# Gated delta-rule and gated linear-attention layers with squared-ReLU MLPs

A Trainium2 kernel in Tile, and a series of changes to it. Each change is traced through the code, then its result is given.

The kernel runs attention-like layers and MLPs over 512 tokens of width 1024; projections such as `proj_cm` take three matmuls on F32R high and low halves per 128-row block (`mm3`). In `gdn`, eight heads are written as generators `rows`, `solve`, `recur` and `finish`, with `project` as a further stream; `Weave` interleaves them at their `yield` statements. A pair such as `"op", h` waits for a mark in `done`, while a pair of numbers hands `Weave` times. Tile orders every other access by the tiles it touches, and `c.in_order(mybir.EngineType.PE)` fixes TensorE to the traced order. PSUM is shared as `ch=2, pj=3, tp=1, ac=2`, and the heads' k, q, v and z rows, except the last head's z row, rotate through three `sil` slots.

## The inputs

The reference program's inputs, by name, type and shape:

~~~text
x: float32 [1, 512, 1024]
a_w_in: float32 [1, 1024, 4128]
a_conv: float32 [1, 5, 3072]
a_alog: float32 [1, 2, 8]
a_dt_bias: float32 [1, 2, 8]
a_norm_g: float32 [1, 128]
a_w_out: float32 [1, 1024, 1024]
b_w_in: float32 [1, 1024, 3104]
b_gate_w2: float32 [1, 2, 16, 512]
b_gate_b: float32 [1, 2, 512]
b_norm_g: float32 [1, 256]
b_w_out: float32 [1, 1024, 1024]
ln1_g: float32 [2, 1024]
ln1_b: float32 [2, 1024]
mlp_w1: float32 [2, 1024, 4096]
mlp_w2: float32 [2, 4096, 1024]
ln2_g: float32 [2, 1024]
ln2_b: float32 [2, 1024]
~~~

## The kernel

This version passes the check below. Parts that the changes do not touch are left out, as marked.

~~~python
import contextlib
import math
import numpy as np
import concourse.bass as bass
from concourse import mybir
from concourse.masks import make_identity
F32 = mybir.dt.float32
F32R = mybir.dt.float32r
BF16 = mybir.dt.bfloat16
F16 = mybir.dt.float16
AF = mybir.ActivationFunctionType
ALU = mybir.AluOpType
AX = mybir.AxisListType
PSUM = bass.MemoryType.PSUM
P = 128
S = 512
D = 1024
KT = D // P
NT = S // P
FF = 4096
ALPHA = 4.0 ** 0.25
LN_EPS = 1e-5
RMS_EPS = 1e-6
class Ctx:
    def __init__(self, tc, nc, pools):
        self.tc, self.nc = tc, nc
        self.const, self.big, self.wst, self.whl, self.small = pools
        nc_ = nc
        self.ident = self.const.tile([P, P], F32, name="ident")
        make_identity(nc_, self.ident[:, :])
        self.xth = self.xtl = self.xt = None
        self.dma_i = 0
        nc.scalar.preload_act_table_set("natural_log_exp_and_others")
    def dma(self, out, in_):
        self.dma_i += 1
        eng = self.nc.sync
        eng.dma_start(out, in_)
    def exp_ln_after(self, ins):
        with self.tc.issue_after(ins.ins):
            self.nc.scalar.preload_act_table_set("natural_log_exp_and_others")
    @contextlib.contextmanager
    def in_order(self, engine):
# ... lines 43 to 47 left out
        for i in list(traced[start:]):
            if i.engine == engine:
                if prev is not None:
                    self.tc.add_manual_dep(
# ... lines 52 to 55 left out
    def banks(self, **bufs):
        with contextlib.ExitStack() as es:
            self.psum = {tag: es.enter_context(self.tc.tile_pool(name="ps" + tag, bufs=n, space=PSUM))
                         for tag, n in bufs.items()}
            yield
    def bank(self, shape, dt, name, tag):
        return self.psum[tag].tile(list(shape), dt, name=name, tag=tag)
    def split(self, src, shape, pool=None):
        nc = self.nc
        if pool is None:
            hi = self.whl.tile(shape, F32R, name="wh", tag="wh")
            lo = self.whl.tile(shape, F32R, name="wl", tag="wl")
        else:
            pool, hi, lo, bufs = pool
            hi = pool.tile(shape, F32R, name=hi, tag=hi, bufs=bufs)
            lo = pool.tile(shape, F32R, name=lo, tag=lo, bufs=bufs)
# ... lines 72 to 74 left out
    def wcols(self, w, c0, n=P, pool=None):
        st = self.wst.tile([P, KT, n], F32, name="wst", tag="wst")
        self.dma(st, w[:, c0:c0 + n].rearrange("(k p) n -> p k n", p=P))
        return self.split(st, [P, KT, n], pool)
    def wrows(self, w, r0, c0, pool=None):
        st = self.wst.tile([P, 2, 512], F32, name="wst", tag="wst")
        self.dma(st, w[r0:r0 + 2 * P, c0:c0 + 512].rearrange("(k p) n -> p k n", p=P))
        return self.split(st, [P, 2, 512], pool)
    def mm3(self, ps, ah, al, bh, bl, start, stop, **kw):
        mm = self.nc.tensor.matmul
        mm(ps, ah, bh, start=start, stop=False, **kw)
        mm(ps, ah, bl, start=False, stop=False, **kw)
        mm(ps, al, bh, start=False, stop=stop, **kw)
    def proj_cm(self, w, c0, tag, n=P, name="pj"):
        wh, wl = self.wcols(w, c0, n)
        ps = self.bank([P, S], F32, name=name, tag=tag)
        for k in range(KT):
            self.mm3(ps[:n, :], wh[:, k, :], wl[:, k, :], self.xth[:, k, :], self.xtl[:, k, :],
                     k == 0, k == KT - 1)
        return ps
# ... lines 95 to 104 left out
    def new_x(self):
        self.xth = self.big.tile([P, KT, S], F32R, name="xth", tag="xth")
        self.xtl = self.big.tile([P, KT, S], F32R, name="xtl", tag="xtl")
# ... lines 108 to 119 left out
    def rsqrt(self, out, x, n, scale, eps):
        nc = self.nc
        v = self.small.tile([P, n], F32, name="rsv", tag="rsv")
        y = self.small.tile([P, n], F32, name="rsy", tag="rsy")
        t = self.small.tile([P, n], F32, name="rst", tag="rst")
# ... lines 125 to 131 left out
    def load_ln(self, g, b, tile):
        out = []
        for i in range(4):
            t = tile(i)
            src = (g, b)[i // 2]
            self.nc.gpsimd.dma_start(t, src[512 * (i % 2):512 * (i % 2) + 512].partition_broadcast(P))
            out.append(t)
        return out
    def layernorm(self, z, out, par, last=False):
        nc = self.nc
        st = self.small.tile([P, 2, 6], F32, name="bst", tag="bst")
        mv = self.small.tile([P, 2], F32, name="bmv", tag="bmv")
        rstd = self.small.tile([P, 1], F32, name="rstd", tag="rstd")
# ... lines 145 to 156 left out
    def new_xt(self):
        self.xt = [self.big.tile([P, D], F32, name=f"xt{t}", tag=f"xt{t}") for t in range(NT)]
    def xh(self, t):
        return [self.xt[t][:, 0:512], self.xt[t][:, 512:1024]]
    def out_part(self, w, ks, lhs, z, tag, hf):
        nc = self.nc
        ws = [self.wrows(w, k * P, hf * 512) for k in ks[::2]]
# ... lines 164 to 171 left out
    def out_pieces(self, w, ks, lhs, z, tag, halves=(0, 1), piece=2):
        for hf in halves:
            ws = [self.wrows(w, k * P, hf * 512) for k in ks[::2]]
            for t in range(NT):
                ps = self.bank([P, 512], F32, name="oa", tag=tag)
                sl = slice(t * P, (t + 1) * P)
                for i, k in enumerate(ks):
                    ah, al = lhs(k, sl)
                    wh, wl = ws[i // 2]
                    self.mm3(ps, ah, al, wh[:, i % 2, :], wl[:, i % 2, :], i == 0, i == len(ks) - 1)
                    if i == len(ks) - 1:
                        self.nc.vector.scalar_tensor_tensor(z[t][hf], z[t][hf], ALPHA, ps, ALU.mult, ALU.add)
                    if i % piece == piece - 1:
                        yield 0.68 * piece, 0.0
# ... lines 186 to 202 left out
def mlp(c, w1, w2, g, b, out=None, extra=None):
    tc, nc = c.tc, c.nc
    V, A, T = nc.vector, nc.scalar, nc.tensor
    G = 4
    GF = FF // G // P
    HF = GF // 2
    HT = S // 2
    with c.banks(pj=2, X=2, Y=2, Z=2), tc.tile_pool(name="mlp", bufs=2) as pool:
        par = c.load_ln(g, b, lambda i: pool.tile([P, 512], F32, name=f"ln{i}", bufs=1))
# ... lines 212 to 214 left out
        RING = {"ah": ("ah", "al", 2), "w2": ("w2h", "w2l", 3), "raw": ("w2r", "w2r", 10)}
        def ring(name):
            return (pool, *RING[name])
        def act(ps, h):
            A.activation(h, ps, AF.Relu)
            A.activation(h, h, AF.Square)
        def raw():
            return pool.tile([P, 2, 512], F32, name="w2r", tag="w2r", bufs=10)
        def load(gi, i, j):
            for q in range(2):
                blocks[i, j, q] = t = raw()
                r = (gi * GF + i * HF + 2 * q) * P
                c.dma(t, w2[r:r + 2 * P, 512 * j:512 * j + 512].rearrange("(k p) n -> p k n", p=P))
# ... lines 228 to 236 left out
        def plus(a, b):
            for q in range(2):
                nc.gpsimd.dma_start(blocks[a + (q,)], blocks[b + (q,)], accum_op=ALU.add)
        def new_h():
            return [pool.tile([P, HF, S], F32, name="h", tag="h", bufs=3) for _ in range(2)]
        def feature(gi, f, h):
            act(c.proj_cm(w1, (gi * GF + f) * P, "pj"), h[f // HF][:, f % HF, :])
        def pair(src, where="ah"):
            return c.split(src, [P, HF, HT], pool=ring(where))
        def add(t, hf, ps, op=ALU.add):
            xs = c.xh(t)[hf]
            if (t, hf) not in touched:
                touched.add((t, hf))
                V.scalar_tensor_tensor(xs, xs, ALPHA, ps, ALU.mult, op)
            else:
                V.tensor_tensor(xs, xs, ps, op)
        def quarters(h):
            return [h[j][:, :, HT * i:HT * i + HT] for i in range(2) for j in range(2)]
        def second(gi, h, a, nxt):
            a11, a12, a21, a22 = quarters(h)
            def banks(tag):
                return [c.bank([P, 512], F32, name="p" + tag, tag=tag) for _ in range(2)]
            def product(bk, a, i, new, by_tile=False):
                if i not in parts:
                    split(i)
# ... lines 262 to 269 left out
            def fetch(i, j):
                if gi + 2 < G:
                    load(gi + 1, i, j)
            X, Y = banks("X"), banks("Y")
# ... lines 274 to 278 left out
            Z = banks("Z")
            product(Z, pair(a12), 2, True)
            s1 = pool.tile([P, HF, HT], F32, name="s1", tag="s1", bufs=1)
# ... lines 282 to 297 left out
            def seventh():
                product(X, pair(a21), 7, False)
                fetch(0, 1)
                for j in range(2):
                    add(2 + j, 1, X[j], ALU.subtract)
                    add(2 + j, 0, X[j])
            def third():
                product(Y, pair(a12), 3, False)
                fetch(1, 1)
                for j in range(2):
                    add(j, 1, Y[j], ALU.subtract)
# ... lines 309 to 312 left out
            W = banks("Z")
# ... lines 314 to 354 left out
        if extra:
            extra(lambda: pool.tile([P, P], F32, name="tmp", tag="tmp", bufs=2))
# ... lines 357 to 360 left out
            def nxt():
                f = next(todo)
                feature(gi + 1, f, nh)
                if f == 6 and more:
                    split(1)
                    nxt.a = pair(quarters(nh)[0])
# ... lines 367 to 369 left out
def load_x(c, x, tags):
    c.new_xt()
    c.new_x()
    for t in range(NT):
        c.dma(c.xt[t], x[t * P:(t + 1) * P, :])
    for t in range(NT):
        last = c.xpose(t, c.xt[t], tags)
    return last
def sel_masks(c, pool, tmp):
# ... lines 379 to 381 left out
    for w in (1, 2, 4, 8, 16, 32, 64, 128):
# ... lines 383 to 390 left out
        if w != 2:
            m = pool.tile([P, P], mybir.dt.uint8, name=f"mu{w}", tag=f"mu{w}", bufs=1)
# ... lines 393 to 399 left out
B_H, B_DV = 4, 256
class GlaConst:
    def __init__(self, c, pool, gate_b, norm_g, tmp):
        nc = c.nc
        self.masks = sel_masks(c, pool, tmp)
        self.gb = pool.tile([P, 2, B_H], F32, name="gb", bufs=1)
        nc.gpsimd.dma_start(self.gb, gate_b.rearrange("n (h p) -> p n h", p=P), allow_slow_non_contiguous=True)
        self.ngb = pool.tile([P, 2, B_H], F32, name="ngb", bufs=1)
        nc.gpsimd.tensor_scalar(self.ngb, self.gb, -1.0, None, ALU.mult)
        self.gcol = pool.tile([P, B_DV // P], F32, name="gcol", bufs=1)
        nc.gpsimd.dma_start(self.gcol, norm_g.rearrange("(i p) -> p i", p=P), allow_slow_non_contiguous=True)
def gla(c, gc, w_in, gate_w2, w_out, ln_g, ln_b):
    tc, nc = c.tc, c.nc
    H = B_H
    with c.banks(ac=2, tp=2, pj=4), tc.tile_pool(name="gla", bufs=2) as pool:
        oth = pool.tile([P, KT, S], F32R, name="oth", tag="oth", bufs=1)
        otl = pool.tile([P, KT, S], F32R, name="otl", tag="otl", bufs=1)
        gst = c.wst.tile([P, KT, 48], F32, name="gst", tag="wst")
# ... lines 418 to 425 left out
        glh = pool.tile([48, S], F32R, name="glh", tag="glh", bufs=1)
        gll = pool.tile([48, S], F32R, name="gll", tag="gll", bufs=1)
        nc.scalar.copy(glh, gps[:48, :])
        nc.vector.tensor_tensor(gll, gps[:48, :], glh.bitcast(F32), ALU.subtract)
        w2f = c.wst.tile([48, S], F32, name="w2f", tag="wst")
# ... lines 431 to 433 left out
        w2h = pool.tile([48, S], F32R, name="w2h", tag="w2h", bufs=1)
        w2l = pool.tile([48, S], F32R, name="w2l", tag="w2l", bufs=1)
        nc.scalar.copy(w2h, w2f)
        nc.vector.tensor_tensor(w2l, w2f, w2h.bitcast(F32), ALU.subtract)
        par = c.load_ln(ln_g, ln_b, lambda i: pool.tile([P, 512], F32, name=f"ln{i}", bufs=1))
# ... lines 439 to 447 left out
            def stream():
                for h in range(H):
                    yield from heads[h].vr()
                    yield from heads[h + 1].qk() if h + 1 < H else c.out_pieces(w_out, early, lhs, z, "pj")
            work = stream()
            def behind(n):
                for _ in range(n):
                    next(work, None)
# ... lines 456 to 475 left out
class GlaHead:
    def __init__(self, c, pool, h, w_in, consts, masks, oth, otl):
        self.c, self.pool, self.h, self.w_in = c, pool, h, w_in
        self.consts, self.masks, self.oth, self.otl = consts, masks, oth, otl
    def t2(self, name, bufs=2):
        return self.pool.tile([P, S], F32, name=name, tag=name, bufs=bufs)
    def gates(self, d):
        c, h = self.c, self.h
        V, A = c.nc.vector, c.nc.scalar
        glh, gll, w2h, w2l, gb, ngb, _ = self.consts
        if d == 0:
            self.F = self.pool.tile([P, 2, S], F32, name="F", tag="F", bufs=2)
# ... lines 488 to 498 left out
    def qk(self, ps=None):
        c, h = self.c, self.h
        A = c.nc.scalar
# ... lines 502 to 514 left out
    def keep(self, i, t, ps):
        if i == 0:
            self.c.nc.scalar.mul(t, ps, float(P) ** -0.5)
        else:
            self.c.nc.scalar.copy(t, ps)
    def vr(self):
        c, h, pool = self.c, self.h, self.pool
        A = c.nc.scalar
        v0 = 2 * B_H * P + h * B_DV
        r0 = v0 + B_H * B_DV
        self.v = pool.tile([P, NT, B_DV], F32, name="v", tag="v", bufs=2)
        self.sr = pool.tile([P, NT, B_DV], F32, name="sr", tag="sr", bufs=2)
        ps = None
        for q in range(KT // 2):
            st = c.wst.tile([P, 2, 2 * B_DV], F32, name="wst", tag="wst")
# ... lines 530 to 546 left out
    def levels(self):
        c, pool, q, k = self.c, self.pool, self.q, self.k
        V, A, T = c.nc.vector, c.nc.scalar, c.nc.tensor
        t2 = self.t2
        F = self.F
        self.E = E = pool.tile([P, 2, S], F32, name="E", tag="E", bufs=1)
        c.nc.gpsimd.memset(E, 1.0)
        self.sc = sc = pool.tile([P, NT, P], F32, name="sc", tag="sc", bufs=2)
        def blk(t, s):
            return t.rearrange("p (b two s) -> p b two s", two=2, s=s)
        def diag(t, s):
            a = t[:, 0, :]
            return bass.AP(a.tensor, a.offset, [list(a.ap[0]), [2 * s, S // (2 * s)], [S + s, 2], [1, s]])
        def score(kh, qh):
            ps = c.bank([P, NT, P], F32, name="scp", tag="ac")
            for n in range(NT):
                sl = slice(n * P, (n + 1) * P)
                T.matmul(ps[:, n, :], kh[:, sl], qh[:, sl], start=True, stop=True)
            return ps
        def bm(s):
            return self.masks[s].unsqueeze(1).to_broadcast([P, NT, P])
# ... lines 568 to 579 left out
            def bc(i, half, idx):
                return blk(F[:, i, :], s)[:, :, half, idx:idx + 1].to_broadcast([P, nb, s])
# ... lines 582 to 595 left out
    def states(self, behind, level):
        c, pool, q, k, v, sc = self.c, self.pool, self.q, self.k, self.v, self.sc
        V, A, T = c.nc.vector, c.nc.scalar, c.nc.tensor
        t2 = self.t2
        F, E = self.F, self.E
# ... lines 601 to 610 left out
        for d in range(2):
# ... lines 612 to 615 left out
            o = pool.tile([P, NT, P], F32, name=f"kdt{d}", tag=f"kdt{d}", bufs=1)
# ... lines 617 to 620 left out
        for i in range(NT - 1):
            for d in range(2):
# ... lines 623 to 625 left out
                ps = c.bank([P, B_DV], F32, name="stp", tag=("ac", "tp")[d])
                T.matmul(ps, kt[d][:, n, :], v[:, n, :], start=True, stop=True)
                nw = pool.tile([P, B_DV], F32, name=f"st{d}", tag=f"st{d}", bufs=3)
                if cur[d] is None:
# ... lines 630 to 634 left out
        self.ss = c.small.tile([P, NT], F32, name="ss", tag="ss")
        self.ob = {}
        for n in (1, 2, 0, 3):
# ... lines 638 to 641 left out
            ops = c.bank([P, B_DV], F32, name="op", tag=("ac", "tp")[n % 2])
            mm = [(sc[:, n, :], v[:, n, :])] + [(qd[d][:, sl], states[d][n]) for d in range(2) if n in states[d]]
            for i, (l, r) in enumerate(mm):
                T.matmul(ops, l, r, start=i == 0, stop=i == len(mm) - 1)
            o = pool.tile([P, B_DV], F32, name="o", tag="o", bufs=4)
            A.copy(o, ops)
            sq = pool.tile([P, B_DV], F32, name="sq", tag="sq", bufs=1)
            A.activation(sq, o, AF.Square, accum_out=self.ss[:, n:n + 1])
            self.ob[n] = o
    def norm(self):
        c, h = self.c, self.h
        V, A, T = c.nc.vector, c.nc.scalar, c.nc.tensor
        gcol = self.consts[-1]
        rs = c.small.tile([P, NT], F32, name="rs", tag="rs")
# ... lines 656 to 664 left out
            A.mul(hi, ps, gcol[:, i:i + 1])
            V.scalar_tensor_tensor(lo, ps, gcol[:, i:i + 1], hi.bitcast(F32), ALU.mult, ALU.subtract)
A_H = 8
NEG = -1e30
class Weave:
    def __init__(self, done):
        self.done, self.t = done, 0.0
        self.ready, self.wants = {}, {}
# ... lines 673 to 708 left out
class GdnConst:
    def __init__(self, c, pool, w_in, a_log, dt_bias, conv_w, norm_g, behind):
        self.c, self.pool = c, pool
        nc = c.nc
        G, V = nc.gpsimd, nc.vector
        self.cum = [pool.tile([P, P], F32, name=f"cum{d}", tag="vn", bufs=9) for d in range(2)]
        for d in range(2):
            self.tri(self.cum[d], d, False, 1.0, 0.0)
        self.ones = pool.tile([P, P], F32, name="ones", tag="vn", bufs=9)
        V.memset(self.ones, 1.0)
        self.pz = {}
        for s in (4, 8, 16, 32, 64):
            self.pz[s] = pool.tile([P, 2 * NT, P], F16, name=f"pz{s}", bufs=1)
            V.memset(self.pz[s], 0.0)
        self.gates(w_in, a_log, dt_bias, behind)
        cw = pool.tile([120, P], F32, name="cw0", tag="cf", bufs=2)
        nc.scalar.dma_start(cw, conv_w.rearrange("k (t p) -> (k t) p", p=P))
        ps = c.bank([P, P], F32, name="cwp", tag="ch")
        nc.tensor.transpose(ps[:, :120], cw, c.ident[:120, :120])
        self.cw = pool.tile([P, 5, 24], F32, name="cw", bufs=1)
        V.tensor_copy(self.cw, ps[:, :120].rearrange("p (k t) -> p k t", k=5))
        self.ng = pool.tile([P, 1], F32, name="ng", bufs=1)
        nc.scalar.dma_start(self.ng, norm_g.unsqueeze(1), allow_slow_non_contiguous=True)
        self.masks()
    def tri(self, t, d, strict, keep, drop):
        G = self.c.nc.gpsimd
        G.memset(t, keep)
        G.affine_select(out=t, in_=t, compare_op=ALU.is_gt if strict else ALU.is_ge, fill=drop, base=0,
                        pattern=[[1 - 2 * d, P]], channel_multiplier=2 * d - 1)
    def masks(self):
        c, pool = self.c, self.pool
        G = c.nc.gpsimd
        self.idb = pool.tile([P, P], BF16, name="idb", bufs=1)
        G.tensor_copy(self.idb, c.ident)
        self.idh = pool.tile([P, P], F16, name="idh", bufs=1)
        G.tensor_copy(self.idh, c.ident)
        sf = pool.tile([P, 2, P], F32, name="self", tag="E", bufs=2)
        G.memset(sf, 0.0)
        for s in range(3):
            G.affine_select(out=sf, in_=sf, compare_op=ALU.not_equal, fill=1.0, base=-2 * s,
                            pattern=[[-1, 2], [0, P]], channel_multiplier=1)
        self.sel = pool.tile([P, 2, P], BF16, name="sel", bufs=1)
        G.tensor_copy(self.sel, sf)
        self.mi = [pool.tile([P, P], BF16, name=f"mi{d}", bufs=1) for d in range(2)]
        for d in range(2):
            t = pool.tile([P, P], F32, name="tri", tag="cf", bufs=2)
            self.tri(t, d, False, 0.0, NEG)
            G.tensor_copy(self.mi[d], t)
        self.rs = pool.tile([P, NT, P], BF16, name="rsp", bufs=1)
        G.memset(self.rs, 0.0)
        self.nd = pool.tile([P, P], F32, name="nd", bufs=1)
        G.tensor_scalar(self.nd, c.ident, -1.0, 1.0, ALU.mult, ALU.add)
        self.same4 = pool.tile([P, P], F16, name="same4", bufs=1)
        self.off = {}
        prev = None
        for w in (4, 8, 16, 32):
            f = pool.tile([P, P], F32, name="blk", tag="cf", bufs=2)
            G.memset(f, 1.0)
            fv = f.rearrange("p (a b) -> p a b", b=w)
            G.affine_select(out=fv, in_=fv, compare_op=ALU.is_ge, fill=0.0, base=0,
                            pattern=[[-w, P // w], [0, w]], channel_multiplier=1)
            G.affine_select(out=fv, in_=fv, compare_op=ALU.is_ge, fill=0.0, base=w - 1,
                            pattern=[[w, P // w], [0, w]], channel_multiplier=-1)
            if w == 4:
                G.tensor_copy(self.same4, f)
            else:
                m = pool.tile([P, NT, P], F16, name=f"off{w // 2}", bufs=1)
                G.tensor_tensor(m, f.unsqueeze(1).to_broadcast([P, NT, P]), prev.unsqueeze(1).to_broadcast([P, NT, P]),
                                ALU.subtract)
                self.off[w // 2] = m
            prev = f
        ic = pool.tile([P, P // 4, 4], F32, name="ic", tag="cf", bufs=2)
# ... lines 781 to 785 left out
        self.ic = pool.tile([P, 4], F16, name="icc", bufs=1)
        G.tensor_copy(self.ic, ic[:, 0, :])
    def gates(self, w_in, a_log, dt_bias, behind):
        c, pool = self.c, self.pool
        nc = c.nc
        G, V = nc.gpsimd, nc.vector
        M = 4 * A_H
        H2 = 2 * A_H
        bia = pool.tile([P, H2], F32, name="bia", bufs=1)
        coef = pool.tile([P, M], F32, name="coef", bufs=1)
        nc.scalar.dma_start(bia, dt_bias.rearrange("d h -> (d h)").partition_broadcast(P))
        nc.scalar.dma_start(coef[:, H2:], a_log.rearrange("d h -> (d h)").partition_broadcast(P))
        st = c.wst.tile([P, KT, M], F32, name="bst", tag="wst")
        b0 = 4 * A_H * P
        c.dma(st, w_in[:, b0:b0 + M].rearrange("(k p) n -> p k n", p=P))
        with c.tc.issue_after(behind.ins):
# ... lines 802 to 806 left out
        yr = pool.tile([M, S], F32, name="yr", tag="E", bufs=2)
# ... lines 808 to 811 left out
        def row(name, tag=None, bufs=1):
            return pool.tile([P, NT, M], F32, name=name, tag=tag or name, bufs=bufs)
        def bc(t, n):
            return t.unsqueeze(1).to_broadcast([P, NT, n])
# ... lines 816 to 835 left out
        self.beta = pool.tile([P, NT, 2, 8], F32, name="beta", bufs=1)
        nc.scalar.activation(self.beta, self.lnb, AF.Exp)
        gps = c.bank([P, 4, NT, 8], F32, name="gcp", tag="ac")
        for d in range(2):
            src = y[:, :, 16 + 8 * d:24 + 8 * d]
            nc.tensor.matmul(gps[:, d, :, :], self.cum[d], src, start=True, stop=True)
            nc.tensor.matmul(gps[:, 2 + d, :, :], self.ones, src, start=True, stop=True)
        self.gc = pool.tile([P, NT, 2, 8], F32, name="gc", bufs=1)
        self.tot = pool.tile([P, NT, 2, 8], F32, name="tot", bufs=1)
# ... lines 845 to 847 left out
        self.egl = pool.tile([P, NT, 2, 8], F32, name="egl", bufs=1)
        nc.scalar.activation(self.egl, self.tot, AF.Exp)
def gdn(c, w_in, conv_w, a_log, dt_bias, norm_g, w_out, ln_g, ln_b, x):
    tc, nc = c.tc, c.nc
    with c.banks(ch=2, pj=3, tp=1, ac=2), tc.tile_pool(name="gdn", bufs=1) as pool:
        last = load_x(c, x, ("ac", "ch", "tp"))
        g = GdnConst(c, pool, w_in, a_log, dt_bias, conv_w, norm_g, last)
        hi = [c.big.tile([P, 2, S], F32R, name=f"oh{t}", tag=f"xt{t}") for t in range(NT)]
        lo = [pool.tile([P, S], F32R, name="ol", tag="ol", bufs=A_H) for h in range(A_H)]
        heads = [GdnHead(c, pool, g, h, w_in, hi[h // 2][:, h % 2, :], lo[h]) for h in range(A_H)]
        lhs = lambda k, sl: (hi[k // 2][:, k % 2, sl], lo[k][:, sl])
        z = [[None, None] for t in range(NT)]
        early = list(range(6))
        def load_z(hf):
            tl = pool.tile([P, NT, S], F32, name="z", tag="sil", bufs=3)
            for t in range(NT):
                z[t][hf] = tl[:, t, :]
                c.dma(z[t][hf], x[t * P:(t + 1) * P, 512 * hf:512 * hf + 512])
        done = set()
        def project():
            todo = [(h, ci) for h in range(A_H) for ci in heads[h].weights()] + [(A_H, 4 * A_H - 1)]
            ws = {0: None}
            for i, (h, ci) in enumerate(todo):
                kind, of = divmod(ci, A_H)
                if i + 1 < len(todo):
                    ws[i + 1] = c.wcols(w_in, todo[i + 1][1] * P)
                if h < A_H and (i == 0 or todo[i - 1][0] != h):
                    if h >= 3:
                        yield "op", h - 3
                    if h >= 4:
                        yield "finish", h - 4
                    heads[h].slots()
                if h == A_H:
                    heads[-1].sz = c.wst.tile([P, S], F32, name="sz", tag="wst")
                if i == 0:
                    ps = g.k0
                else:
# ... lines 885 to 890 left out
                A = nc.scalar
                if kind < 3:
                    head = heads[of]
                    head.conv(head.sil[:, (1, 0, 2)[kind], :], ps, ci)
                    if h == 0 and kind == 0:
                        c.exp_ln_after(A.activation(head.kq, head.kq, AF.Silu))
                        done.add(("kq", 0))
                    elif kind == 2:
                        t = head.sil if h else head.v
                        if h:
                            heads[h - 1].sz = head.sil[:, 3, :]
                        c.exp_ln_after(A.activation(t, t, AF.Silu))
                        done.add(("kq", h))
                        if h:
                            done.add(("vz", h - 1))
                elif h < A_H:
                    A.copy(heads[h].sil[:, 3, :], ps)
                else:
                    c.exp_ln_after(A.activation(heads[-1].sz, ps, AF.Silu))
                    done.add(("vz", A_H - 1))
                yield 0.69, 0.0
            yield "finish", early[-1]
            for hf in range(2):
                yield "op", early[-1] + hf
                load_z(hf)
                yield from c.out_pieces(w_out, early, lhs, z, "pj", (hf,), 1)
        def each(what):
            for head in heads:
                yield from getattr(head, what)(done)
        with c.in_order(mybir.EngineType.PE):
            Weave(done).run({w: each(w) for w in ("solve", "recur", "rows", "finish")}, project())
        par = c.load_ln(ln_g, ln_b, lambda j: pool.tile([P, S], F32, name="lnp", tag=("ath", "atl", "a4", "Xd")[j]))
        c.new_x()
        c.new_xt()
        c.out_last(w_out, [6, 7], lhs, z, ("ac", "pj"), par)
class GdnHead:
    def __init__(self, c, pool, g, h, w_in, ohi, olo):
        self.c, self.pool, self.g, self.h, self.w_in, self.ohi, self.olo = c, pool, g, h, w_in, ohi, olo
    def t2(self, name, bufs, dt=F32):
        return self.pool.tile([P, NT, P], dt, name=name, tag=name, bufs=bufs)
    def t8(self, name, bufs):
        return self.pool.tile([P, 2 * NT, P], F16, name=name, tag=name, bufs=bufs)
    def bank(self, name, dt=F32, shape=(P, NT, P), tag="ac"):
        return self.c.bank(shape, dt, name, tag)
    def kc(self, n):
        return self.kq[:, 0, n * P:(n + 1) * P]
    def qc(self, n):
        return self.kq[:, 1, n * P:(n + 1) * P]
    def conv(self, a, ps, ci):
        V, A, g = self.c.nc.vector, self.c.nc.scalar, self.g
# ... lines 941 to 946 left out
    def weights(self):
        h = self.h
        out = [] if h == 0 else [3 * A_H + h - 1]
        return out + [A_H + h, h, 2 * A_H + h]
    def slots(self):
        self.sil = self.pool.tile([P, 4, S], F32, name="sil", tag="sil", bufs=3)
        self.kq = self.sil[:, 0:2, :]
        self.v = self.sil[:, 2, :]
    def rows(self, done):
        c, pool, g, h = self.c, self.pool, self.g, self.h
        V, A, T = c.nc.vector, c.nc.scalar, c.nc.tensor
        yield "kq", h
        yield 0.0, 4.0 if h == 0 else 5.5
        kq = self.kq
        ssp = c.small.tile([P, 2, NT], F32, name="ssp", tag="ssp")
        junk = pool.tile([P, P], F32, name="junk", tag="junk", bufs=2)
        for i in range(2):
            ps = self.bank("ktp", tag="tp")
            for n in range(NT):
                T.transpose(ps[:, n, :], kq[:, i, n * P:(n + 1) * P], c.ident)
            if i == 0:
                self.kt = self.t2("kt", 3)
                A.copy(self.kt, ps)
            for n in range(NT):
                A.activation(junk, ps[:, n, :], AF.Square, accum_out=ssp[:, i, n:n + 1])
            yield 0.45, 4.0 if i == 0 else 6.0
        lnr = c.small.tile([P, 2, NT], F32, name="lnr", tag="lnr")
# ... lines 974 to 977 left out
        rw = c.small.tile([P, NT, 2], F32, name="rw", tag="rw")
        c0 = c.small.tile([P, NT, 2], F32, name="c0", tag="c0")
        self.cj = cj = c.small.tile([P, NT, 2], F32, name="cj", tag="cj")
        gc, lnb = g.gc[:, :, :, h], g.lnb[:, :, :, h]
        rk = lnr[:, 0, :].unsqueeze(2).to_broadcast([P, NT, 2])
        V.tensor_tensor(rw, gc, rk, ALU.add)
        rs = g.rs
        r1 = c.small.tile([P, NT, 2], F32, name="r1", tag="r1")
# ... lines 986 to 991 left out
        for n in range(NT):
            T.transpose(rtp[:, n, :], rs[:, n, :], g.idb)
        self.rt = pool.tile([P, S], BF16, name="rt", tag="rt", bufs=2)
        A.copy(self.rt, rtp.rearrange("p n i -> p (n i)"))
        V.tensor_tensor(c0, rk, gc, ALU.subtract)
        V.tensor_tensor(cj, c0, lnb, ALU.add)
        self.fq = c.small.tile([P, NT], F32, name="fq", tag="fq")
        V.tensor_tensor(self.fq, lnr[:, 1, :], lnr[:, 0, :], ALU.subtract)
        A.activation(self.fq, self.fq, AF.Exp)
        neg = c.small.tile([P, NT, 2], F32, name="neg", tag="neg")
        A.activation(neg, rw, AF.Exp)
        V.tensor_scalar(neg, neg, -1.0, None, ALU.mult)
        kds = c.small.tile([P, NT, 2], F32, name="kds", tag="kds")
        V.tensor_tensor(kds, c0, g.tot[:, :, :, h], ALU.add)
        A.activation(kds, kds, AF.Exp)
        V.tensor_tensor(kds, kds, g.beta[:, :, :, h], ALU.mult)
        self.neg, self.kds = neg, kds
        yield 0.25, 2.0
        done.add(("rows", h))
    def solve(self, done):
        c, pool, g, h = self.c, self.pool, self.g, self.h
        V, A, T, G = c.nc.vector, c.nc.scalar, c.nc.tensor, c.nc.gpsimd
        U = 2 * NT
        t8 = self.t8
        yield "rows", h
        kk = self.bank("kk", tag="tp")
        for n in range(NT):
            T.matmul(kk[:, n, :], self.kc(n), self.kc(n), start=True, stop=True)
        yield 0.9, 0.0
        eps, self.qd = [], []
        for d in range(2):
            ps = self.bank("ep")
            T.matmul(ps, g.sel[:, d, :], self.rt, start=True, stop=True)
            x = self.t2("qd", 4)
            A.activation(x, ps, AF.Exp)
            V.tensor_tensor(x, self.kq[:, 1, :].rearrange("p (n i) -> p n i", n=NT), x, ALU.mult)
            self.qd.append(x)
            eps.append(ps)
        yield 0.45, 2.2
        ath, atl = t8("ath", 1), t8("atl", 1)
        kks = self.t2("on", 2)
        V.tensor_tensor(kks, kk, g.nd.unsqueeze(1).to_broadcast([P, NT, P]), ALU.mult)
        ex = []
        for d, ps in enumerate(eps):
            T.matmul(ps, g.idb, g.mi[d].unsqueeze(1).to_broadcast([P, NT, P]), start=False, stop=True, skip_group_check=True)
            e = self.t2("E", 2)
            for n in range(NT):
                A.activation(e[:, n, :], ps[:, n, :], AF.Exp, bias=self.cj[:, n, d:d + 1])
            at = kks if d else self.t2("on", 2)
            V.tensor_tensor(at, e, kks, ALU.mult)
            us = slice(d * NT, (d + 1) * NT)
            A.copy(ath[:, us, :], at)
            G.tensor_tensor(atl[:, us, :], at, ath[:, us, :], ALU.subtract)
            ex.append(e)
        a4 = t8("a4", 1)
        V.tensor_tensor(a4, ath, g.same4.unsqueeze(1).to_broadcast([P, U, P]), ALU.mult)
        yield 0.45, 7.5
        icb = g.ic.unsqueeze(1).to_broadcast([P, U, 4])
        dc = None
        for it in range(3):
            ps = self.bank("hp", shape=(P, U, 4))
            for u in range(U):
                T.matmul(ps[:, u, :], a4[:, u, :], g.ic if dc is None else dc[:, u, :], start=True, stop=True)
            nd = pool.tile([P, U, 4], F16, name="dc", tag="dc", bufs=2)
            V.tensor_tensor(nd, icb, ps, ALU.subtract)
            dc = nd
            if it < 2:
                yield 0.25, 1.3
        dd = t8("Dd", 1)
        V.tensor_tensor(dd.rearrange("p u (b c) -> p u b c", c=4),
                        dc.unsqueeze(2).to_broadcast([P, U, 32, 4]),
                        g.same4.rearrange("p (b c) -> p b c", c=4).unsqueeze(1).to_broadcast([P, U, 32, 4]), ALU.mult)
        yield 0.25, 2.0
        xp = self.bank("xp", F16, (P, U, P))
        for u in range(U):
            T.transpose(xp[:, u, :], dd[:, u, :], g.idh)
        xd = t8("Xd", 1)
        A.copy(xd, xp)
        def half(t, s, i):
            v = t.rearrange("p (d n) (b two s) -> p d (n b) two s", d=2, two=2, s=s)
            a, b = v[:, 0:1, :, i, :], v[:, 1:2, :, 1 - i, :]
            layout = [list(q) for q in a.ap]
            layout[1] = [b.offset - a.offset, 2]
            return bass.AP(a.tensor, a.offset, layout)
        def both(m, s):
            v = m.rearrange("p n (b two s) -> p (n b) two s", two=2, s=s)
            a, b = v[:, :, 0, :], v[:, :, 1, :]
            layout = [list(q) for q in a.ap]
            return bass.AP(a.tensor, a.offset, layout[:1] + [[b.offset - a.offset, 2]] + layout[1:])
        def cols(t, u, s, i):
            return t[:, u, :].rearrange("p (b two s) -> p b two s", two=2, s=s)[:, :, i ^ (u // NT), :]
        def prod(lhs, rhs, s, i):
            ps = self.bank("lv", shape=(P, U, 64 // s, s))
            for u in range(U):
                T.matmul(ps[:, u, :, :], lhs[:, u, :], cols(rhs, u, s, i), start=True, stop=True)
            return ps.rearrange("p (d n) b s -> p d (n b) s", d=2)
        dirs = [slice(0, NT), slice(NT, U)]
        for s in (4, 8, 16, 32):
            pd = g.pz[s]
            ps = prod(ath, dd, s, 0)
            if s < 32:
                V.tensor_tensor(half(pd, s, 0), ps, both(g.off[s], s), ALU.mult)
# ... lines 1094 to 1096 left out
                        r0, c0 = 64 * b + s * (1 - d), 64 * b + s * d
                        A.copy(pd[r0:r0 + s, dirs[d], c0:c0 + s],
                               ps.rearrange("p d (n b) s -> p d n b s", n=NT)[r0:r0 + s, d, :, b, :])
            yield 0.7 if s == 4 else 0.25, 1.8 if s in (4, 32) else 1.4
            ps = prod(xd, pd, s, 0)
            px = prod(pd, xd, s, 1)
            V.tensor_tensor(half(dd, s, 0), half(dd, s, 0), ps, ALU.subtract)
            V.tensor_tensor(half(xd, s, 1), half(xd, s, 1), px, ALU.subtract)
            yield 0.5, 1.4
        pd = g.pz[64]
        row = lambda i: slice(64 * i, 64 * i + 64)
        ps = prod(ath, dd, 64, 0)
        for d in range(2):
            A.mul(pd[row(1 - d), dirs[d], row(d)], ps[row(1 - d), d, :, :], -1.0)
        yield 0.25, 1.5
        ps = prod(xd, pd, 64, 0)
        px = prod(pd, xd, 64, 1)
        for d in range(2):
            A.copy(dd[row(1 - d), dirs[d], row(d)], ps[row(1 - d), d, :, :])
        for d in range(2):
            A.copy(xd[row(d), dirs[d], row(1 - d)], px[row(d), d, :, :])
        yield 0.5, 2.2
        rr = t8("a4", 1)
        for d in range(2):
            us = dirs[d]
            ps = self.bank("nw")
            for n in range(NT):
                u = d * NT + n
                T.matmul(ps[:, n, :], ath[:, u, :], dd[:, u, :], start=True, stop=False)
                T.matmul(ps[:, n, :], atl[:, u, :], dd[:, u, :], start=False, stop=True)
            V.scalar_tensor_tensor(rr[:, us, :], ps, -1.0, dd[:, us, :], ALU.mult, ALU.subtract)
        yield 0.9, 0.0
        qk = self.bank("qk")
        for n in range(NT):
            T.matmul(qk[:, n, :], self.kc(n), self.qc(n), start=True, stop=True)
        yield 0.9, 2.0
        if h:
            yield "op", h - 1
        self.qke = []
        for d, e in enumerate(ex):
            t = self.t2("qke", 2)
            V.tensor_tensor(t, e, qk, ALU.mult)
            self.qke.append(t)
        self.xf = pool.tile([P, U, P], F32, name="xf", tag="xf", bufs=1)
        for d in range(2):
            us = dirs[d]
            ps = self.bank("nw")
            for n in range(NT):
                u = d * NT + n
                T.matmul(ps[:, n, :], rr[:, u, :], xd[:, u, :], start=True, stop=True)
            V.scalar_tensor_tensor(self.xf[:, us, :], xd[:, us, :], 2.0, ps, ALU.mult, ALU.add)
        yield 0.45, 0.0
        ps = self.bank("ktp", tag="tp")
        for n in range(NT):
            T.transpose(ps[:, n, :], self.v[:, n * P:(n + 1) * P], c.ident)
        self.vt = self.t2("vt", 2)
        A.copy(self.vt, ps)
        yield 0.45, 1.4
        done.add(("solve", h))
    def recur(self, done):
        c, pool, g, h = self.c, self.pool, self.g, self.h
        V, A, T = c.nc.vector, c.nc.scalar, c.nc.tensor
        yield "solve", h
        states, vns = [{}, {}], [{}, {}]
        cur = [None, None]
        for step in range(NT):
            ns = (step, NT - 1 - step)
            rhs = [None, None]
            for d, n in enumerate(ns):
                if cur[d] is None:
                    rhs[d] = self.vt[:, n, :]
                else:
                    m1 = self.bank("m1", shape=(P, P), tag="ch")
                    T.matmul(m1, self.kc(n), cur[d], start=True, stop=True)
                    rhs[d] = pool.tile([P, P], F32, name="r", tag="r", bufs=3)
                    V.scalar_tensor_tensor(rhs[d], m1, self.neg[:, n, d:d + 1], self.vt[:, n, :], ALU.mult, ALU.add)
            if step:
                yield 0.45, 1.3
            vds = [None, None]
            for d, n in enumerate(ns):
                m2 = self.bank("m2", shape=(P, P), tag="ch")
                T.matmul(m2, self.xf[:, d * NT + n, :], rhs[d], start=True, stop=True)
                states[d][n] = cur[d]
                if step < NT - 1:
                    vds[d] = pool.tile([P, P], F32, name="vd", tag="vd", bufs=3)
                    A.mul(vds[d], m2, self.kds[:, n, d:d + 1])
                vn = pool.tile([P, P], F32, name="vn", tag="vn", bufs=9)
                A.copy(vn, m2)
                vns[d][n] = vn
            yield 0.45, 1.4
            if step < NT - 1:
                for d, n in enumerate(ns):
                    m3 = self.bank("m3", shape=(P, P), tag="ch")
                    T.matmul(m3, self.kt[:, n, :], vds[d], start=True, stop=True)
                    sn = pool.tile([P, P], F32, name="sn", tag="sn", bufs=10)
                    if cur[d] is None:
                        A.copy(sn, m3)
                    else:
                        V.scalar_tensor_tensor(sn, cur[d], g.egl[:, n, d, h:h + 1], m3, ALU.mult, ALU.add)
                    cur[d] = sn
                yield 0.45, 1.3
        self.op = op = self.bank("op", tag="ch")
        for n in (1, 2, 0, 3):
            mm = [(self.qke[d][:, n, :], vns[d][n]) for d in range(2)]
            mm += [(self.qd[d][:, n, :], states[d][n]) for d in range(2) if states[d][n] is not None]
            for i, (l, r) in enumerate(mm):
                T.matmul(op[:, n, :], l, r, start=i == 0, stop=i == len(mm) - 1)
            yield 0.9 if n in (1, 2) else 0.68, 0.0
        done.add(("op", h))
    def finish(self, done):
        yield "op", self.h
        c, pool, g, op = self.c, self.pool, self.g, self.op
        V, A, T = c.nc.vector, c.nc.scalar, c.nc.tensor
        ss = c.small.tile([P, NT], F32, name="oss", tag="ss")
        junk = pool.tile([P, P], F32, name="junk", tag="junk", bufs=2)
        for n in range(NT):
            A.activation(junk, op[:, n, :], AF.Square, accum_out=ss[:, n:n + 1])
        rs_ = c.small.tile([P, NT], F32, name="ors", tag="rs")
# ... lines 1215 to 1225 left out
        p = pool.tile([P, S], F32, name="p", tag="on", bufs=2)
# ... lines 1227 to 1231 left out
_INS = ["x", "a_w_in", "a_conv", "a_alog", "a_dt_bias", "a_norm_g", "a_w_out", "b_w_in", "b_gate_w2",
        "b_gate_b", "b_norm_g", "b_w_out", "ln1_g", "ln1_b", "mlp_w1", "mlp_w2", "ln2_g", "ln2_b"]
def body(tc, nc, a, out):
    with contextlib.ExitStack() as es:
        def pool(name, bufs, **kw):
            return es.enter_context(tc.tile_pool(name=name, bufs=bufs, **kw))
# ... lines 1238 to 1241 left out
        with tc.tile_pool(name="gcst", bufs=1) as gp:
# ... lines 1243 to 1247 left out
def kernel(**inputs):
# ... lines 1249 to 1253 left out
    for name in _INS:
        v = np.ascontiguousarray(inputs[name])
        arrays[f"in_{name}"] = v
        aps[name] = nc.dram_tensor(f"in_{name}", v.shape, mybir.dt.from_np(v.dtype), kind="ExternalInput").ap()
    out = nc.dram_tensor("out_0", (1, S, D), F32, kind="ExternalOutput").ap()
# ... lines 1259 to 1263 left out
~~~

## The check

Each version is built for the chip and then run in the instruction-level simulator with its race detector on. The run must end, and the outputs must be finite and agree with the reference within bounds. A version can fail by a data race (a PSUM bank conflict among them), a semaphore race, a deadlock, NaN or inf, wrong values, a read of memory that it has not written, or a refusal by the build. The simulator fills memory that was never written with NaN and refuses most reads of bytes that still belong to an earlier tile. Tile gives a tile its slot at its first write; tiles of one tag take their slots in the order in which the code first writes them, while other ready work may be reordered; a deadlock over slots is found when the kernel is built.

## Change 1, to the kernel above

~~~diff
--- before.py
+++ after.py
@@ -878,7 +878,8 @@
                         yield "finish", h - 4
                     heads[h].slots()
                 if h == A_H:
-                    heads[-1].sz = c.wst.tile([P, S], F32, name="sz", tag="wst")
+                    yield "finish", A_H - 4
+                    heads[-1].sz = pool.tile([P, 4, S], F32, name="sil", tag="sil", bufs=3)[:, 0, :]
                 if i == 0:
                     ps = g.k0
                 else:
@@ -911,7 +912,6 @@
                 yield 0.69, 0.0
             yield "finish", early[-1]
             for hf in range(2):
-                yield "op", early[-1] + hf
                 load_z(hf)
                 yield from c.out_pieces(w_out, early, lhs, z, "pj", (hf,), 1)
         def each(what):
~~~

The change puts the last head's `sz` in a new `sil` tile after a wait for `finish` of head 4, and drops the "op" waits before `load_z`. Two things are to be checked: whether the `sil` slot given to `sz` is freed without work queued behind it, and whether each `load_z` half gets its slot before `out_pieces`, holding `pj` banks, stops the PE order.

`sil` has three slots, and heads 0 to 7 write its first eight tiles, so the new `sz` is the ninth and follows head 5. Head 5's tile is read by its own `recur` through `kc`, and its fourth plane is `heads[4].sz`. `yield "finish", A_H - 4` covers the latter; `yield "finish", early[-1]` covers `recur` 5, since `finish` opens with `yield "op", self.h`. `sz` gets its slot.

The first `z` half is now the tenth tile and needs head 6's slot, which `finish` 5 does not cover. `finish` 5 and the end of `solve` 6 both wait for "op" of head 5; `recur` 6 starts only after two more groups of `solve` 6, and eight groups of 0.45 with gaps of 1.3 or 1.4, 14.3 in all, precede its last `m1`. Eighteen `out_pieces` pieces, 12.2, fill the three `pj` banks with `t` = 0, 1, 2, and no mark now holds `project` back until that `m1` is placed.

The matmul of `t` = 3 waits for a bank. Banks are freed by `scalar_tensor_tensor` on `z[t][hf]`, which needs the `z` load, which needs head 6's slot, which needs that `m1`. Once the `m1` is queued behind the matmul, neither can run. The second half has the same fault over head 7, but is met later.

Verdict: it deadlocks.

Result: the version deadlocked.

~~~text
DeadlockException: Deadlock detected!
Tile wh_5079 (needed by I-5081, InstTensorCopy from kernel.py::72) is waiting for a slot of tag 'wh' (without tag= or offset=, a tile's tag is its name) of pool 'whl' (bufs=3); all of that tag's slots are held by wh_4797, wh_4803, wh_4809.
Tile z_4790 (needed by I-4791, InstDMACopy from kernel.py::37) is waiting for a slot of tag 'sil' of pool 'gdn' (bufs=3); all of that tag's slots are held by sil_3427, sil_4056, sil_4416.
Tile wst_5650 (needed by I-5651, InstDMACopy from kernel.py::37) is waiting for a slot of tag 'wst' (without tag= or offset=, a tile's tag is its name) of pool 'wst' (bufs=3); all of that tag's slots are held by wst_5077, wst_5083, wst_5089.
[cut]
~~~

## Change 2, to the kernel above

~~~diff
--- before.py
+++ after.py
@@ -1097,25 +1097,25 @@
                         r0, c0 = 64 * b + s * (1 - d), 64 * b + s * d
                         A.copy(pd[r0:r0 + s, dirs[d], c0:c0 + s],
                                ps.rearrange("p d (n b) s -> p d n b s", n=NT)[r0:r0 + s, d, :, b, :])
-            yield 0.7 if s == 4 else 0.25, 1.8 if s in (4, 32) else 1.4
+            yield 0.7 if s == 4 else 0.25, 1.2
             ps = prod(xd, pd, s, 0)
             px = prod(pd, xd, s, 1)
             V.tensor_tensor(half(dd, s, 0), half(dd, s, 0), ps, ALU.subtract)
             V.tensor_tensor(half(xd, s, 1), half(xd, s, 1), px, ALU.subtract)
-            yield 0.5, 1.4
+            yield 0.5, 1.2
         pd = g.pz[64]
         row = lambda i: slice(64 * i, 64 * i + 64)
         ps = prod(ath, dd, 64, 0)
         for d in range(2):
             A.mul(pd[row(1 - d), dirs[d], row(d)], ps[row(1 - d), d, :, :], -1.0)
-        yield 0.25, 1.5
+        yield 0.25, 1.2
         ps = prod(xd, pd, 64, 0)
         px = prod(pd, xd, 64, 1)
         for d in range(2):
             A.copy(dd[row(1 - d), dirs[d], row(d)], ps[row(1 - d), d, :, :])
         for d in range(2):
             A.copy(xd[row(d), dirs[d], row(1 - d)], px[row(d), d, :, :])
-        yield 0.5, 2.2
+        yield 0.5, 1.3
         rr = t8("a4", 1)
         for d in range(2):
             us = dirs[d]
~~~

The change alters the second number of several `yield` statements in the merge levels of `solve`, so `Weave` may place other streams' PE work differently there. Two things are to be checked: whether `pd`, `dd` and `xd` are ordered between writer and reader by traced accesses rather than by those numbers, and whether every PE order that results lets the `ac`, `tp` and `ch` banks be freed.

Each level writes `pd` first: `V.tensor_tensor(half(pd, s, 0), ps, both(g.off[s], s), ALU.mult)` while `s < 32`, an `A.copy` into `pd` at 32, `A.mul` at 64. `prod(xd, pd, s, 0)` and `prod(pd, xd, s, 1)` read it on TensorE, and the two `ALU.subtract` lines rewrite `dd` and `xd` for the next level. `half` builds its `bass.AP` on `a.tensor`, so these are accesses to tracked tiles and Tile takes the waits from them. A yielded number names no tile. A smaller one can bring a matmul into the order sooner, and there it still waits for its writer.

At every altered yield, each `lv` bank taken so far has its readers already traced. With two `ac` banks, the next product therefore needs only vector or scalar work over matmuls placed before it. `solve` holds no `tp` bank there: `kks` has read `kk`, and `ktp` comes later. `recur` reads each `m1`, `m2` and `m3` bank of `ch` inside its own group and hands `op` to `finish` through the mark `("op", h)`, which is untouched.

Verdict: it passes the check.

Result: the version passed the check.

## Change 3, to the kernel above

~~~diff
--- before.py
+++ after.py
@@ -1045,7 +1045,7 @@
             ex.append(e)
         a4 = t8("a4", 1)
         V.tensor_tensor(a4, ath, g.same4.unsqueeze(1).to_broadcast([P, U, P]), ALU.mult)
-        yield 0.45, 7.5
+        yield 0.45, 6.0
         icb = g.ic.unsqueeze(1).to_broadcast([P, U, 4])
         dc = None
         for it in range(3):
@@ -1056,12 +1056,12 @@
             V.tensor_tensor(nd, icb, ps, ALU.subtract)
             dc = nd
             if it < 2:
-                yield 0.25, 1.3
+                yield 0.25, 0.7
         dd = t8("Dd", 1)
         V.tensor_tensor(dd.rearrange("p u (b c) -> p u b c", c=4),
                         dc.unsqueeze(2).to_broadcast([P, U, 32, 4]),
                         g.same4.rearrange("p (b c) -> p b c", c=4).unsqueeze(1).to_broadcast([P, U, 32, 4]), ALU.mult)
-        yield 0.25, 2.0
+        yield 0.25, 1.6
         xp = self.bank("xp", F16, (P, U, P))
         for u in range(U):
             T.transpose(xp[:, u, :], dd[:, u, :], g.idh)
~~~

The change lowers the second number of three yields in the part of `solve` that builds `a4`, `dc` and `dd`. Two things are to be checked: whether the matmuls and transposes reading `a4`, `dc` and `dd` wait for their writers whatever those numbers are, and whether the PE order that `Weave` then produces leaves no `ac` bank or `dc` slot waiting on later PE work.

`V.tensor_tensor(a4, ath, ...)` writes `a4`, and three rounds of eight matmuls read it. Each round ends with `V.tensor_tensor(nd, icb, ps, ALU.subtract)`, whose result becomes `dc`, the moving operand of the next round. The third `dc` is expanded into `dd`, which `T.transpose(xp[:, u, :], dd[:, u, :], g.idh)` reads. Every one of these reads follows a traced write to the same tile, so Tile makes the TensorE instruction wait. The numbers 6.0, 0.7 and 1.6 enter none of those dependencies.

At the first altered yield both `ep` banks have been read by the `Exp` activations into `e`. An `hp` bank is read by its subtraction before the round's yield. `xp` is 8 x 128 fp16, 2 KiB, one bank by the Trainium skill's PSUM page, and `A.copy(xd, xp)` reads it in the same group. `dc` has two slots: the third tile takes the first one's, whose readers are the eight matmuls of round two, already placed. Whatever other stream enters at these yields, each release needs only TensorE work ahead of it.

Verdict: it passes the check.

Result: the version passed the check.

## Change 4, to the kernel above

~~~diff
--- before.py
+++ after.py
@@ -1129,8 +1129,8 @@
         qk = self.bank("qk")
         for n in range(NT):
             T.matmul(qk[:, n, :], self.kc(n), self.qc(n), start=True, stop=True)
-        yield 0.9, 2.0
         if h:
+            yield 0.9, 0.0
             yield "op", h - 1
         self.qke = []
         for d, e in enumerate(ex):
@@ -1146,13 +1146,14 @@
                 T.matmul(ps[:, n, :], rr[:, u, :], xd[:, u, :], start=True, stop=True)
             V.scalar_tensor_tensor(self.xf[:, us, :], xd[:, us, :], 2.0, ps, ALU.mult, ALU.add)
         yield 0.45, 0.0
+        yield "vz", h
         ps = self.bank("ktp", tag="tp")
         for n in range(NT):
             T.transpose(ps[:, n, :], self.v[:, n * P:(n + 1) * P], c.ident)
         self.vt = self.t2("vt", 2)
         A.copy(self.vt, ps)
-        yield 0.45, 1.4
         done.add(("solve", h))
+        yield 0.45, 1.0
     def recur(self, done):
         c, pool, g, h = self.c, self.pool, self.g, self.h
         V, A, T = c.nc.vector, c.nc.scalar, c.nc.tensor
~~~

The change makes the yield after the `qk` matmuls conditional on `h`, adds a wait for "vz" before `self.v` is transposed, and marks "solve" done before the last yield. Two things are to be checked: whether `project` can reach the point that marks "vz" for head `h` without needing `solve` of that head, and whether all that `recur` reads is traced when "solve" is marked.

`done.add(("vz", h - 1))` stands under `kind == 2`, so "vz" of head `h` is marked when `project` traces the v column of head `h + 1`; for head 7 it is marked under `h == A_H`, before `yield "finish", early[-1]`. To enter head `h + 1`, `project` waits for "op" of `h - 2` and "finish" of `h - 3`. `each("solve")` takes heads in order, so both heads passed `solve` before head `h` began it. At the wait `solve` holds no unread bank: `qke` has read `qk`, and the `xf` operations have read both `nw` banks. `project` can reach the mark.

`recur` reads `vt`, `xf`, `qke`, `qd`, `kt`, `neg`, `kds`, `kq` and `g.egl`. `A.copy(self.vt, ps)` is the line above `done.add(("solve", h))`; `xf`, `qke` and `qd` are written earlier in `solve`, and the rest is traced before the marks "kq" and "rows". `xf` has one slot and `qke` two for two tiles, but `yield "op", h - 1` comes first, so `recur` of the previous head has traced all its reads. Every slot passes on.

Verdict: it passes the check.

Result: the version passed the check.
